# A change to a kernel

A Trainium2 kernel in Tile. Each change is traced through the code before it is run; then its result is given, and at the end why.

## The inputs

From the reference program:

~~~python
D_MODEL = 1024
BATCH = 1
SEQ = 1024
DEPTH = 1
DEC_BATCH = 1
DEC_SEQ = 64
PAST_LEN = 128
CHUNK = 64
PLE_DIM = 256
W_A = D_MODEL
N_BLOCKS_A = 16
BLOCK_A = W_A // N_BLOCKS_A
CONV_W = 4
LRU_C = 8.0
N_HEADS_B = 16
HEAD_DIM = 64
W_B = N_HEADS_B * HEAD_DIM
Q_BLOCK = 128
N_BRANCH = 2
D_IN_TOTAL = 2 * W_A + 4 * W_B + N_HEADS_B + N_BRANCH * D_MODEL
EPS = 1e-6
kernel_name = "hawk_fox_parallel_stream_step"
_drawn_inputs = setup_inputs
def setup_inputs(seed: int = 0) -> dict:
    key = jax.random.key(seed)
    ks = jax.random.split(key, 32)
    f32 = jnp.float32
    nrm = lambda k, shape, s=1.0: (jax.random.normal(k, shape, f32) * s)
    u_a = jax.random.uniform(ks[20], (DEPTH, W_A), f32, minval=0.9, maxval=0.999)
    a0 = u_a ** (1.0 / LRU_C)
    return {
        "x_prompt": nrm(ks[0], (BATCH, SEQ, D_MODEL)),
        "x_sample": nrm(ks[1], (DEC_BATCH, DEC_SEQ, D_MODEL)),
        "p_prompt": nrm(ks[2], (DEPTH, BATCH, SEQ, PLE_DIM)),
        "p_sample": nrm(ks[3], (DEPTH, DEC_BATCH, DEC_SEQ, PLE_DIM)),
        "cache_k": nrm(ks[4], (DEPTH, DEC_BATCH, PAST_LEN, N_HEADS_B, HEAD_DIM)),
        "cache_v": nrm(ks[5], (DEPTH, DEC_BATCH, PAST_LEN, N_HEADS_B, HEAD_DIM)),
        "cache_logf": jax.nn.log_sigmoid(3.0 + nrm(ks[6], (DEPTH, DEC_BATCH, PAST_LEN, N_HEADS_B))),
        "state_h": nrm(ks[7], (DEPTH, DEC_BATCH, W_A), 0.5),
        "state_conv": nrm(ks[8], (DEPTH, DEC_BATCH, CONV_W - 1, W_A)),
        "w_in": nrm(ks[9], (DEPTH, D_MODEL, D_IN_TOTAL), D_MODEL ** -0.5),
        "conv_w": nrm(ks[10], (DEPTH, CONV_W, W_A), 0.5),
        "conv_b": nrm(ks[11], (DEPTH, W_A), 0.01),
        "w_rg_a": nrm(ks[12], (DEPTH, N_BLOCKS_A, BLOCK_A, BLOCK_A), BLOCK_A ** -0.5),
        "b_rg_a": nrm(ks[13], (DEPTH, W_A), 0.01),
        "w_rg_x": nrm(ks[14], (DEPTH, N_BLOCKS_A, BLOCK_A, BLOCK_A), BLOCK_A ** -0.5),
        "b_rg_x": nrm(ks[15], (DEPTH, W_A), 0.01),
        "a_param": jnp.log(a0) - jnp.log1p(-a0),
        "b_f": 3.0 + nrm(ks[16], (DEPTH, N_HEADS_B), 0.5),
        "w_branch": nrm(ks[17], (DEPTH, N_BRANCH, W_A, D_MODEL), W_A ** -0.5),
        "w_o": nrm(ks[18], (DEPTH, D_MODEL, D_MODEL), D_MODEL ** -0.5),
        "g_pre": 1.0 + nrm(ks[19], (DEPTH, D_MODEL), 0.01),
        "g_post": 1.0 + nrm(ks[21], (DEPTH, D_MODEL), 0.01),
        "w_ple_gate": nrm(ks[22], (DEPTH, D_MODEL, D_MODEL), D_MODEL ** -0.5),
        "w_ple_proj": nrm(ks[23], (DEPTH, PLE_DIM, D_MODEL), PLE_DIM ** -0.5),
        "g_ple": 1.0 + nrm(ks[24], (DEPTH, D_MODEL), 0.01),
    }
def setup_inputs(seed=0):
    import zlib
    import numpy as np
    out = dict(_drawn_inputs(seed))
    spreads = {}
    factors = {'cache_logf': 14.419,
     'b_rg_a': 46.096,
     'b_rg_x': 42.548,
     'g_pre': 5.664,
     'g_post': 42.057,
     'g_ple': 64.0,
     'state_conv': 2.946,
     'conv_b': 5.969}
    for name, (base, spread) in spreads.items():
        noise = np.random.default_rng([zlib.crc32(name.encode()), seed]).standard_normal(out[name].shape)
        drawn = base * np.exp(spread * noise) if base else spread * noise
        out[name] = __import__('jax').numpy.asarray(drawn.astype(out[name].dtype))
    for name, factor in factors.items():
        out[name] = (out[name] * factor).astype(out[name].dtype)
    return out
~~~

## The kernel

This version passes the check below. Parts that the changes do not touch are left out, as marked.

~~~python
from collections import deque
import concourse.bass as bass
import concourse.tile as tile
from concourse import mybir
F32 = mybir.dt.float32
F32R = mybir.dt.float32r
AF = mybir.ActivationFunctionType
ALU = mybir.AluOpType
AX = mybir.AxisListType
P = 128
D = 1024
KT = D // P
SEQ = 1024
DEC = 64
T = SEQ + DEC
NBLK = SEQ // P
PAST = 128
NH = 16
HD = 64
NP = NH // 2
PLE = 256
EPS = 1e-6
NEG = -1e30
C_XA, C_GA, C_Q, C_K, C_V, C_GB, C_FL, C_MA, C_MB = (
    0, 1024, 2048, 3072, 4096, 5120, 6144, 6160, 7184)
CH = [(0, 364), (364, 364), (728, 360)]
VCH = [(0, 346), (346, 346), (692, 348)]
W_SC = 1092
GC = 364
LAT_S0, LAT_S1, LAT_T, LAT_V = 2500.0, 3200.0, 2500.0, 1500.0
AHEAD = 4000
GA_EARLY = (1, 3, 5)
LN1P = [1.0 / 15, 1.0 / 13, 1.0 / 11, 1.0 / 9, 1.0 / 7, 1.0 / 5, 1.0 / 3]
class Pool:
    def __init__(self, tc, **kw):
        self.guard = tc.tile_pool(**kw)
        self.pool = self.guard.__enter__()
    def tile(self, *a, **kw):
        return self.pool.tile(*a, **kw)
    def close(self):
        self.guard.__exit__(None, None, None)
def hybrid_step(tc, a, o):
    nc = tc.nc
    PSUM = bass.MemoryType.PSUM
    act, dve, pool, pe, sp = nc.scalar, nc.vector, nc.gpsimd, nc.tensor, nc.sync
    def sb(name, bufs=1, side=None):
        kw = {"side": side} if side else {}
        return Pool(tc, name=name, bufs=bufs, reuse_waits="tile", **kw)
    def ps(name, bufs=1):
        return Pool(tc, name=name, bufs=bufs, space=PSUM, reuse_waits="tile")
    def f(ap):
        return ap.bitcast(F32)
    def copy_act(out, in_, scale=1.0):
        act.activation(out=out, in_=in_, func=AF.Copy, scale=scale)
    def sub(eng, out, in0, in1):
        eng.tensor_tensor(out=out, in0=in0, in1=in1, op=ALU.subtract)
    dram = Pool(tc, name="dram", bufs=1, space=bass.MemoryType.DRAM)
    d_rows = dram.tile([NH, 6, SEQ], F32, name="d_rows")
    d_cs = dram.tile([2, NH, PAST + DEC], F32, name="d_cs")
    d_ma = dram.tile([KT, P, T], F32, name="d_ma")
    d_mb = dram.tile([KT, P, T], F32, name="d_mb")
    d_y = dram.tile([NP, P, T], F32, name="d_y")
    d_gb = dram.tile([KT, P, T], F32, name="d_gb")
    d_ga = dram.tile([KT, P, T], F32, name="d_ga")
    d_mix = dram.tile([KT, P, T], F32, name="d_mix")
    cst = sb("cst")
    warm = cst.tile([P, 1], F32, name="warm")
    dve.memset(warm[:, :], 1.0)
    act.activation(out=warm[:, :], in_=warm[:, :], func=AF.Sqrt)
    ident = cst.tile([P, P], F32, name="ident")
# ... lines 71 to 73 left out
    mask = cst.tile([P, P], F32, name="mask")
# ... lines 75 to 77 left out
    mask_s = cst.tile([P, PAST + DEC], F32, name="mask_s")
# ... lines 79 to 83 left out
    head_of = cst.tile([2, P], F32, name="head_of")
# ... lines 85 to 89 left out
    ones = cst.tile([P, PAST + DEC], F32, name="ones")
    pool.memset(ones[:, :], 1.0)
    vt = cst.tile([P, 96], F32, name="vt")
    sp4 = cst.tile([P, KT], F32, name="sp4")
    nsp8 = cst.tile([P, KT], F32, name="nsp8")
    fin = cst.tile([P, 8, KT], F32, name="fin")
    fl = cst.tile([P, NBLK + 1, NH], F32, name="fl")
    lp = cst.tile([P, NH], F32, name="lp")
    small = sb("small", bufs=4)
    def tiny(n, name, w=1, tag=None):
        return small.tile([P, w], F32, name=name, tag=tag or name)[:n, :]
    def rstd_of(ss, out, scale, tmp=None):
        n = ss.shape[0]
        v, y, t = tmp or [tiny(n, f"r_{c}") for c in "vyt"]
        dve.tensor_scalar(out=v, in0=ss, scalar1=scale, scalar2=EPS, op0=ALU.mult, op1=ALU.add)
        act.activation(out=y, in_=v, func=AF.Sqrt)
        dve.reciprocal(out=y, in_=y)
        dve.tensor_tensor(out=t, in0=y, in1=y, op=ALU.mult)
        dve.tensor_tensor(out=t, in0=t, in1=v, op=ALU.mult)
        dve.tensor_scalar(out=t, in0=t, scalar1=-0.5, scalar2=1.5, op0=ALU.mult, op1=ALU.add)
        dve.tensor_tensor(out=out, in0=y, in1=t, op=ALU.mult)
    def half_log1p_exp_neg_abs(pl, x, w, name):
        e, s, q = (pl.tile([P, w], F32, name=f"{name}_{k}")[:, :] for k in "esq")
# ... lines 113 to 123 left out
    def three(out, ah, al, bh, bl, start, stop):
        pe.matmul(out, ah, bh, start=start, stop=False)
        pe.matmul(out, ah, bl, start=False, stop=False)
        pe.matmul(out, al, bh, start=False, stop=stop)
    def passes(out, pairs):
        for i, ((ah, al), (bh, bl)) in enumerate(pairs):
            three(out, ah, al, bh, bl, i == 0, i == len(pairs) - 1)
    def passes_half(out, pairs):
        n = len(pairs)
        for i, (xhl, (bh, bl)) in enumerate(pairs):
            if i == 0:
                pe.matmul(out, xhl, bh, start=True, stop=False)
            pe.matmul(out[:DEC, :], xhl[:, :DEC], bl, start=False, stop=False)
            if i > 0:
                pe.matmul(out, xhl, bh, start=False, stop=(i == n - 1))
    def panel_steps(pl, wh, wl, xs, evac, chunks=CH):
        for c, (t0, n) in enumerate(chunks):
            acc = pl.tile([P, 512], F32, name="acc", tag="acc")
            for k in range(KT):
                three(acc[:, :n], wh[:, k, :], wl[:, k, :], xs[k][0][:, t0:t0 + n], xs[k][1][:, t0:t0 + n],
                      k == 0, k == KT - 1)
                if k == KT - 1:
                    evac(c, t0, n, acc[:, :n])
                yield
    def run(steps):
        for _ in steps:
            pass
# ... lines 151 to 168 left out
    def choose():
        if qk_left and may_project[0](qk_left[0]) and len(gates) <= n_gates - 2:
            p = qk_left.popleft()
            ks, qs_ = (w_in[:, c + p * P:c + (p + 1) * P] for c in (C_K, C_Q))
            return [(ks, ("k", p)), (qs_, ("q", p))]
        if gates:
            src, dst = gates.popleft()
            return [(src, ("r", dst))]
        if not qk_left and later:
            return [later.popleft()]
        return []
    def fetch(src, tag):
        raw = wpool.tile([P, KT, P], F32, name="wraw")
        tc.keep_in_program_order(sp.dma_start(raw[:, :, :], src.rearrange("(k p) n -> p k n", p=P)))
        ahead.append([tag, raw, None])
    chosen = deque()
    def look_ahead():
        while len(ahead) < 2:
            if not chosen:
                chosen.extend(choose())
            if not chosen:
                return
            fetch(*chosen.popleft())
    def split_next(eng):
        if ahead and ahead[0][2] is None:
            raw = ahead[0][1]
            wh = wpool.tile([P, KT, P], F32R, name="wh")
            wl = wpool.tile([P, KT, P], F32R, name="wl")
            copy_act(wh[:, :, :], raw[:, :, :])
            sub(eng, wl[:, :, :], raw[:, :, :], f(wh[:, :, :]))
            ahead[0][2] = (wh, wl)
    def panel(eng=None):
        look_ahead()
        if not ahead:
            return None
        split_next(eng or dve)
        tag, _, w = ahead.popleft()
        look_ahead()
        split_next(eng or dve)
        return tag, w
    def spill(dst, t0, n, z):
        s = wpool.tile([P, GC], F32, name="st")
        copy_act(s[:, :n], z)
        act.dma_start(dst[:, t0:t0 + n], s[:, :n])
    mm = ps("mm", bufs=2)
    xpool = sb("xpool")
    XH = [xpool.tile([P, 4, T], F32R, name=f"xh{g}") for g in range(2)]
    XL = [xpool.tile([P, 4, T], F32R, name=f"xl{g}") for g in range(2)]
# ... lines 217 to 220 left out
    g_pre = p1.tile([P, D], F32, name="g_pre")
    bf = p1.tile([P, NH], F32, name="bf")
    x_src = [(a["x_prompt"][b * P:(b + 1) * P, :], P, b * P) for b in range(NBLK)]
    x_src.append((a["x_sample"], DEC, SEQ))
    wvh = p1.tile([P, KT, 1040], F32R, name="wvh")
    wvl = p1.tile([P, KT, 1040], F32R, name="wvl")
    wf_raw = p1.tile([P, KT, NH], F32, name="wf_raw")
    xsl = p1.tile([P, KT, P], F32R, name="xsl")
    x_in = []
    x_nm = {}
    def load_x(b):
        src, n, _ = x_src[b]
        t = p1.tile([P, D], F32, name="x_in", tag="x_in", bufs=2)
        sp.dma_start(t[:n, :], src)
        x_in.append(t)
    def load_wv(k):
        raw = p1.tile([P, D], F32, name="wv_raw", tag="wv_raw", bufs=3)
        sp.dma_start(raw[:, :], w_in[k * P:(k + 1) * P, C_V:C_V + D])
        copy_act(wvh[:, k, :D], raw[:, :])
        sub(dve, wvl[:, k, :D], raw[:, :], f(wvh[:, k, :D]))
    def norm_x(b):
        _, n, t0 = x_src[b]
        x = x_in[b]
        xn = p1.tile([P, D], F32, name="xn", tag="xn", bufs=1)
        ss = tiny(n, "ss")
        act.activation(out=xn[:n, :], in_=x[:n, :], func=AF.Square, accum_out=ss)
        r = tiny(n, "r_r")
        rstd_of(ss, r, 1.0 / D)
        dve.scalar_tensor_tensor(out=xn[:n, :], in0=x[:n, :], scalar=r, in1=g_pre[:n, :],
                                 op0=ALU.mult, op1=ALU.mult)
        x_nm[b] = xn
    def turn_x(b):
        _, n, t0 = x_src[b]
        xn = x_nm.pop(b)
        for g in range(2):
            tp = p1t.tile([P, 4, P], F32, name="tp", tag="tp")
# ... lines 257 to 277 left out
    vec = p1.tile([96, P], F32, name="vec")
# ... lines 279 to 285 left out
    for b in range(NBLK + 1):
        _, n, t0 = x_src[b]
# ... lines 288 to 292 left out
        accs = [p1v.tile([P, 512], F32, name="vacc", tag="vacc") for _ in VCH]
        def weights(k, c):
            c0, w = VCH[c]
            return wvh[:, k, c0:c0 + w], wvl[:, k, c0:c0 + w]
        def evac_v(c):
# ... lines 298 to 300 left out
            v_sb = p1.tile([P, VCH[-1][1]], F32, name="v_sb", tag="v_sb", bufs=2)
            copy_act(v_sb[:n, :wv], acc[:n, :wv])
            if b == NBLK:
                lo = p1.tile([DEC, VCH[-1][1]], F32, name="v_lo", tag="v_lo", bufs=1)
# ... lines 305 to 311 left out
        if b == 0:
# ... lines 313 to 319 left out
            vt_p = p1t.tile([P, 4, P], F32, name="vt_p", tag="tp")
# ... lines 321 to 323 left out
        for c, (_, w) in enumerate(VCH):
# ... lines 325 to 337 left out
    tri = p1b.tile([P, P], F32, name="tri")
# ... lines 339 to 344 left out
    lf = p1b.tile([P, NBLK + 1, NH], F32, name="lf")
# ... lines 346 to 350 left out
    def gate_panel():
        (_, dst), w = panel()
        run(panel_steps(mm, *w, xs, lambda c, t0, n, z: spill(dst, t0, n, z)))
    gate_panel()
    nb = NBLK * NH
    cum_p = p1t.tile([P, 512], F32, name="cum_p", tag="tp")
    pe.matmul(cum_p[:, :nb], tri[:, :], lf2[:, :nb], start=True, stop=True)
    tot_p = p1v.tile([P, 512], F32, name="tot_p", tag="vacc")
    pe.matmul(tot_p[:, :nb], ones[:, :P], lf2[:, :nb], start=True, stop=True)
    cs_p = p1v.tile([P, 512], F32, name="cs_p", tag="vacc")
    pe.matmul(cs_p[:, :NH], tri[:, :], lp[:, :], start=True, stop=True)
    cs_p2 = p1v.tile([P, 512], F32, name="cs_p2", tag="vacc")
    pe.matmul(cs_p2[:DEC, :NH], ones[:, :DEC], lp[:, :], start=True, stop=False)
    pe.matmul(cs_p2[:DEC, :NH], tri[:DEC, :DEC], lf[:DEC, NBLK, :], start=False, stop=True)
    off = p1b.tile([P, NBLK, NH], F32, name="off")
# ... lines 366 to 368 left out
    cum = p1b.tile([P, NBLK, NH], F32, name="cum")
    cum2 = cum.rearrange("p b h -> p (b h)")
    dve.tensor_tensor(out=cum2, in0=cum_p[:, :nb], in1=off.rearrange("p b h -> p (b h)"), op=ALU.add)
    cs = p1b.tile([P, 2, NH], F32, name="cs")
# ... lines 373 to 375 left out
    for half in range(2):
        ct = p1t.tile([P, 512], F32, name="ct", tag="tp")
        for j in range(4):
            pe.transpose(ct[:NH, j * P:(j + 1) * P], cum[:, half * 4 + j, :], ident[:, :])
        cr = p1b.tile([NH, 6, 512], F32R, name="cr", tag="cr", bufs=2)
# ... lines 381 to 387 left out
    cs_t = p1t.tile([P, 512], F32, name="cs_t", tag="tp")
    pe.transpose(cs_t[:NH, :PAST], cs[:, 0, :], ident[:, :])
    pe.transpose(cs_t[:NH, PAST:PAST + DEC], cs[:DEC, 1, :], ident[:DEC, :DEC])
    cs_r = p1b.tile([NH, 2, PAST + DEC], F32, name="cs_r")
# ... lines 392 to 396 left out
    neg = p1b.tile([P, KT], F32, name="neg")
# ... lines 398 to 408 left out
    qs = p2.tile([P, P], F32, name="qs")
    pool.memset(qs[:, :], 0.0)
    diag = [tuple(p2.tile([P, 512], F32R, name=f"diag{i}{s}") for s in "hl") for i in range(2)]
# ... lines 412 to 418 left out
    def spent(ns):
        now[0] += ns
    def project_k(p):
        for j in range(2):
            h = 2 * p + j
            t = {n: p2.tile([P, SEQ], F32R, name=n, tag=n, bufs=3) for n in ("q1", "q2", "k1", "k2")}
# ... lines 425 to 427 left out
        k_t[p] = p2.tile([P, T], F32, name="k_t", tag="k_t", bufs=1)
        def evac(c, t0, n, z):
            m = min(n, SEQ - t0)
            copy_act(k_t[p][:, t0:t0 + n], z)
            for j in range(2):
                t, zj = heads[2 * p + j], z[j * HD:(j + 1) * HD, :m]
                copy_act(t["k1"][:HD, t0:t0 + m], zj)
                sub(dve, t["k2"][:HD, t0:t0 + m], zj, f(t["k1"][:HD, t0:t0 + m]))
            if c == len(CH) - 1:
                for j in range(2):
                    t = heads[2 * p + j]
                    sp.dma_start(f(t["k1"][HD:, :]), f(t["k1"][:HD, :]))
        return evac
    def project_q(p):
        def evac(c, t0, n, z):
            m = min(n, SEQ - t0)
            for j in range(2):
                t, zj = heads[2 * p + j], z[j * HD:(j + 1) * HD, :m]
                copy_act(t["q1"][:HD, t0:t0 + m], zj, HD ** -0.5)
                dve.scalar_tensor_tensor(out=t["q1"][HD:, t0:t0 + m], in0=zj, scalar=HD ** -0.5,
                                         in1=f(t["q1"][:HD, t0:t0 + m]), op0=ALU.mult, op1=ALU.subtract)
            if m < n:
                for j in range(2):
                    js = slice(j * HD, (j + 1) * HD)
                    copy_act(qs[js, js], z[js, m:n], HD ** -0.5)
            if c == len(CH) - 1:
                for j in range(2):
                    t = heads[2 * p + j]
                    sp.dma_start(f(t["q2"][:HD, :]), f(t["q1"][:HD, :]))
                qk_at[p] = now[0] + 5000.0
# ... lines 458 to 478 left out
    def load_v(p):
        raw = p2.tile([P, NBLK, P], F32, name="v_raw", tag="v_raw", bufs=1)
        sp.dma_start(raw[:, :, :], o["v_prompt"][:, p * P:(p + 1) * P].rearrange("(b q) d -> q b d", q=P))
        for j in range(2):
            vv = p2.tile([P, NBLK, 2, HD], F32R, name="vv", tag="vv", bufs=3)
            src = raw[:, :, j * HD:(j + 1) * HD]
            pool.tensor_copy(vv[:, :, 0, :], src)
            sub(pool, vv[:, :, 1, :], src, f(vv[:, :, 0, :]))
            heads_v[2 * p + j] = vv
    heads_v = {}
    smp = {}
    def load_sample(p):
        cols = slice(p * P, (p + 1) * P)
        L = PAST + DEC
        t = {n: p2.tile(s, F32, name=n, tag=n, bufs=1) for n, s in
             (("kc", [P, P]), ("vc", [P, P]), ("vn", [DEC, P]), ("ckr", [2, L]), ("cqr", [1, P]))}
        sp.dma_start(t["kc"][:, :], a["cache_k"][:, cols])
        sp.dma_start(t["vc"][:, :], a["cache_v"][:, cols])
        sp.dma_start(t["vn"][:, :], o["v_sample"][:, cols])
        sp.dma_start(t["ckr"][:, :], d_cs[1, 2 * p:2 * p + 2, :])
        sp.dma_start(t["cqr"].rearrange("o (h t) -> o h t", h=2), d_cs[0:1, 2 * p:2 * p + 2, PAST:])
        smp[p] = t
    def scores(h, q2, par, pr):
# ... lines 502 to 506 left out
        s = p2s.tile([P, 1024 if big else 512], F32, name="s2" if big else "s1", tag="s2" if big else "s1")
# ... lines 508 to 533 left out
    def turn(u, g, q2, pr):
        tp = p2t.tile([P, 512], F32, name="tp2", tag="tp2")
# ... lines 536 to 541 left out
        else:
            th = p2.tile([P, 512], F32R, name="th", tag="th", bufs=2)
            tl = p2.tile([P, 512], F32R, name="tl", tag="tl", bufs=2)
# ... lines 545 to 553 left out
    def values(u, g, h, q2):
        vv = heads_v[h]
        if g == 0:
            pvs[u] = p2v.tile([P, 512], F32, name="pv", tag="pv")
# ... lines 558 to 566 left out
        if g == q2:
            lo = p2.tile([HD, 256], F32, name="lo", tag="lo", bufs=1)
            y = p2.tile([HD, 256], F32, name="y", tag="y", bufs=2)
# ... lines 570 to 573 left out
    def keys_out(p, g):
        bs = range(4 * g, min(4 * g + 4, NBLK + 1))
        tp = p2t.tile([P, 512], F32, name="tpk", tag="tp2")
        st = p2.tile([P, 512], F32, name="k_st", tag="k_st", bufs=1)
# ... lines 578 to 589 left out
    LS = PAST + DEC
    def sample_keys(p):
        t = smp[p]
        t["ks"] = p2.tile([P, LS], F32, name="ks", tag="ks", bufs=1)
        tp = p2t.tile([P, 512], F32, name="tps", tag="tp2")
        pe.transpose(tp[:, :P], t["kc"][:, :], ident[:, :])
        spent(109.0)
        copy_act(t["ks"][:, :PAST], tp[:, :P])
        pool.tensor_copy(t["ks"][:, PAST:], k_t[p][:, SEQ:])
    def sample_scores(p):
        t = smp[p]
        s = p2s.tile([P, 512], F32, name="s1", tag="s1")
# ... lines 602 to 609 left out
        pr = t["pr"] = p2.tile([P, LS], F32, name="prs", tag="prs", bufs=1)
# ... lines 611 to 613 left out
    def sample_turn(p):
        t = smp[p]
        pr = t["pr"]
        tp = p2t.tile([P, 512], F32, name="tps2", tag="tp2")
        pe.transpose(tp[:, :P], pr[:, :PAST], ident[:, :])
        pe.transpose(tp[:DEC, P:2 * P], pr[:, PAST:], ident[:, :])
        spent(218.0)
        pt = t["pt"] = p2.tile([P, 2, P], F32, name="pts", tag="pts", bufs=1)
        copy_act(pt[:, 0, :], tp[:, :P])
        copy_act(pt[:DEC, 1, :], tp[:DEC, P:2 * P])
    def sample_values(p):
        t = smp.pop(p)
        pv = p2v.tile([P, 512], F32, name="pvs", tag="pv")
        pe.matmul(pv[:, :P], t["vc"][:, :], t["pt"][:, 0, :], start=True, stop=False)
        pe.matmul(pv[:, :P], t["vn"][:, :], t["pt"][:DEC, 1, :], start=False, stop=True)
        spent(440.0)
        ys = p2.tile([P, DEC], F32, name="ys", tag="ys", bufs=1)
        for j in range(2):
            js = slice(j * HD, (j + 1) * HD)
            dve.tensor_copy(ys[js, :], pv[js, js])
        sp.dma_start(d_y[p][:, SEQ:], ys[:, :])
    units = [(h, q2) for h in range(NH) for q2 in (0, 3, 1, 2)]
    U = len(units)
    UP = 8
# ... lines 638 to 682 left out
    def go(step):
        kind, x, i = step
        if kind == "s":
            h, q2 = units[x]
            big = q2 >= 2
            if i == 0:
                prs[x] = [p2.tile([P, 1024 if big else 512], F32, name="pb" if big else "pm",
# ... lines 690 to 724 left out
    def buffers_free(p):
        return p == 0 or all(x in done for x in (("s", UP * (p - 1) + 3, 1), ("ss", p - 1, 0), ("ko", p - 1, 2)))
# ... lines 727 to 730 left out
    while s_q or t_q or v_q:
# ... lines 732 to 740 left out
        elif not next(fill, False):
            at, best = min((r, i) for i, r in ((i, ready(q[0])) for i, q in enumerate((s_q, v_q, t_q)) if q)
                           if r is not None)
            now[0] = max(now[0], at)
# ... lines 745 to 748 left out
    p2.close()
    mm.close()
    mm = ps("mm8", bufs=5)
    ypool = sb("ypool", side="right")
    ya = [(ypool.tile([P, T], F32R, name=f"yah{k}"), ypool.tile([P, T], F32R, name=f"yal{k}")) for k in range(KT)]
    p3 = sb("p3")
    us, gws = {}, {}
    def cv(v, k):
        return vt[:, v + k:v + k + 1]
    def recur_in(k):
        raw = p3.tile([P, 2, P], F32, name="g_raw")
        gh = p3.tile([P, 2, P], F32R, name="g_h")
        gl = p3.tile([P, 2, P], F32R, name="g_l")
        pool.memset(raw[:, :, :], 0.0)
        for i, name in enumerate(("w_rg_a", "w_rg_x")):
            for j in range(2):
                js = slice(j * HD, (j + 1) * HD)
                sp.dma_start(raw[js, i, js], a[name][2 * k + j])
        xp = p3.tile([P, W_SC + 3], F32, name="xp")
        pool.memset(xp[:, 0:3], 0.0)
        pool.memset(xp[:, W_SC + 2:W_SC + 3], 0.0)
        hist = vt[:, V_HIST:V_HIST + 24].rearrange("p (j k) -> p j k", k=KT)
        pool.tensor_copy(xp[:, SEQ + 3:SEQ + 6], hist[:, :, k])
        def evac(c, t0, n, z):
            m = min(n, SEQ - t0)
            copy_act(xp[:, t0 + 3:t0 + 3 + m], z[:, :m])
            if m < n:
                copy_act(xp[:, SEQ + 6:SEQ + 6 + DEC], z[:, m:n])
        tag, w = panel()
        assert tag == ("x", k)
        run(panel_steps(mm, *w, xs, evac))
        copy_act(gh[:, :, :], raw[:, :, :])
        sub(pool, gl[:, :, :], raw[:, :, :], f(gh[:, :, :]))
        pool.tensor_copy(fin[:, 0:3, k], xp[:, SEQ:SEQ + 3])
        pool.tensor_copy(fin[:, 3:6, k], xp[:, W_SC - 1:W_SC + 2])
        u = p3.tile([P, W_SC], F32, name="u")
        dve.tensor_scalar(out=u[:, :], in0=xp[:, 0:W_SC], scalar1=cv(V_CW, k), scalar2=cv(V_CB, k),
                          op0=ALU.mult, op1=ALU.add)
        for tap in range(1, 4):
            dve.scalar_tensor_tensor(out=u[:, :], in0=xp[:, tap:tap + W_SC], scalar=cv(V_CW + tap * KT, k),
                                     in1=u[:, :], op0=ALU.mult, op1=ALU.add)
        uh = p3.tile([P, W_SC], F32R, name="uh")
        ul = p3.tile([P, W_SC], F32R, name="ul")
        copy_act(uh[:, :], u[:, :])
        sub(dve, ul[:, :], u[:, :], f(uh[:, :]))
        us[k], gws[k] = (u, uh, ul), (gh, gl)
    def recur(k):
        col = slice(k, k + 1)
        (u, uh, ul), (gh, gl) = us.pop(k), gws.pop(k)
        r = p3.tile([P, W_SC], F32, name="r")
        x = p3.tile([P, W_SC], F32, name="x")
        for i, (dst, bias) in enumerate(((r, V_BA), (x, V_BX))):
            for c in range(3):
                cs_ = slice(c * GC, (c + 1) * GC)
                acc = mm.tile([P, 512], F32, name="gacc", tag="acc")
                three(acc[:, :GC], gh[:, i, :], gl[:, i, :], uh[:, cs_], ul[:, cs_], True, True)
                act.activation(out=dst[:, cs_], in_=acc[:, :GC], func=AF.Sigmoid, bias=cv(bias, k))
        e = p3.tile([P, W_SC], F32, name="e")
        act.activation(out=e[:, :], in_=r[:, :], func=AF.Exp, scale=nsp8[:, col])
        act.activation(out=r[:, :], in_=r[:, :], func=AF.Tanh, scale=sp4[:, col])
        pool.tensor_tensor(out=x[:, :], in0=x[:, :], in1=u[:, :], op=ALU.mult)
        q = u
        act.activation(out=q[:, :], in_=r[:, :], func=AF.Sqrt)
        dve.scalar_tensor_tensor(out=r[:, :], in0=e[:, :], scalar=1.0, in1=r[:, :], op0=ALU.add, op1=ALU.mult)
        dve.tensor_scalar(out=r[:, :], in0=r[:, :], scalar1=-1.0, scalar2=1.0, op0=ALU.mult, op1=ALU.add)
        dve.scalar_tensor_tensor(out=q[:, :], in0=e[:, :], scalar=1.0, in1=q[:, :], op0=ALU.add, op1=ALU.mult)
        dve.tensor_tensor(out=x[:, :], in0=x[:, :], in1=q[:, :], op=ALU.mult)
        pool.memset(r[:, SEQ:SEQ + 3], 0.0)
        pool.tensor_copy(x[:, SEQ + 2:SEQ + 3], cv(V_H0, k))
        dve.tensor_tensor_scan(out=e[:, :], data0=r[:, :], data1=x[:, :], initial=0.0, op0=ALU.mult, op1=ALU.add)
        pool.tensor_copy(fin[:, 6, col], e[:, SEQ - 1:SEQ])
        pool.tensor_copy(fin[:, 7, col], e[:, W_SC - 2:W_SC - 1])
        states[k] = e
    states, silus = {}, {}
    def own_gate(k):
        sg = silus[k] = p3.tile([P, T], F32, name="sg")
        def evac(c, t0, n, z):
            c_ = slice(t0, t0 + n)
            act.activation(out=sg[:, c_], in_=z, func=AF.Sigmoid)
            dve.tensor_tensor(out=sg[:, c_], in0=z, in1=sg[:, c_], op=ALU.mult)
        if k in GA_EARLY:
            sp.dma_start(sg[:, :], d_ga[k])
            for t0, n in CH:
                s = wpool.tile([P, GC], F32, name="st")
                act.activation(out=s[:, :n], in_=sg[:, t0:t0 + n], func=AF.Sigmoid)
                dve.tensor_tensor(out=sg[:, t0:t0 + n], in0=s[:, :n], in1=sg[:, t0:t0 + n], op=ALU.mult)
            return
        tag, w = panel()
        assert tag == ("g", k)
        run(panel_steps(mm, *w, xs, evac))
    def recur_out(k):
        e, sg = states.pop(k), silus.pop(k)
        dve.tensor_tensor(out=sg[:, :SEQ], in0=e[:, :SEQ], in1=sg[:, :SEQ], op=ALU.mult)
        dve.tensor_tensor(out=sg[:, SEQ:], in0=e[:, SEQ + 3:SEQ + 3 + DEC], in1=sg[:, SEQ:], op=ALU.mult)
        copy_act(ya[k][0][:, :], sg[:, :])
        sub(dve, ya[k][1][:, :], sg[:, :], f(ya[k][0][:, :]))
    class Held:
        def __init__(self, want, tag, xs):
            got, self.w = panel()
            assert got == want
            self.xs = xs
            self.accs = [mm.tile([P, 512], F32, name=tag, tag=tag, **({"bufs": 3} if tag == "held" else {}))
                         for _ in CH]
        def part(self, ks, evac=None):
            for c, (t0, n) in enumerate(CH):
                for k in ks:
                    three(self.accs[c][:, :n], self.w[0][:, k, :], self.w[1][:, k, :],
                          self.xs[k][0][:, t0:t0 + n], self.xs[k][1][:, t0:t0 + n], k == 0, k == KT - 1)
                if evac:
                    evac(c, t0, n, self.accs[c][:, :n])
    recur_in(0)
    for k in range(KT - 1):
        recur_in(k + 1)
        recur(k)
        own_gate(k)
# ... lines 864 to 870 left out
    recur_out(k)
    first.append(Held(("a", 1), "acc", ya))
    first[1].part(range(k))
    p3.close()
    xpool.close()
    ybpool = sb("ybpool")
    yb = [tuple(ybpool.tile([P, T], F32R, name=f"yb{i}{k}") for i in "hl") for k in range(KT)]
    p4 = sb("p4", bufs=2)
    def branch_b(k):
        t = p4.tile([P, T], F32, name="yb_in")
        z = p4.tile([P, T], F32, name="gb_in")
        s = p4.tile([P, T], F32, name="gb_s", bufs=1)
        sp.dma_start(t[:, :], d_y[k])
        sp.dma_start(z[:, :], d_gb[k])
        act.activation(out=s[:, :], in_=z[:, :], func=AF.Sigmoid)
        pool.tensor_tensor(out=t[:, :], in0=t[:, :], in1=z[:, :], op=ALU.mult)
        dve.tensor_tensor(out=t[:, :], in0=t[:, :], in1=s[:, :], op=ALU.mult)
        h, l = yb[k]
        copy_act(h[:, :], t[:, :])
        sub(dve, l[:, :], t[:, :], f(h[:, :]))
    def gate_in(pl, src):
        g = pl.tile([P, T], F32, name="gate", tag="gate", bufs=2)
        sp.dma_start(g[:, :], src)
        act.activation(out=g[:, :], in_=g[:, :], func=AF.Sigmoid)
        return g
    g_next = gate_in(p4, d_ma[0])
    for of in range(KT):
# ... lines 898 to 900 left out
        def evac_a(c, t0, n, z):
            s = wpool.tile([P, GC], F32, name="st")
            dve.tensor_tensor(out=s[:, :n], in0=z, in1=g[:, t0:t0 + n], op=ALU.mult)
            sp.dma_start(d_mix[of][:, t0:t0 + n], s[:, :n])
# ... lines 905 to 911 left out
        if of == 2:
            ft_p = mm.tile([P, 512], F32, name="ft_p", tag="acc")
            pe.transpose(ft_p[:64, :P], fin.rearrange("p s k -> p (s k)"), ident[:, :])
            ft = p4.tile([64, P], F32, name="ft", bufs=1)
# ... lines 916 to 922 left out
    NQ = 4
    QW = D // NQ
# ... lines 925 to 927 left out
    mix = [tuple(mxpool.tile([P, T], F32R, name=f"mx{i}{of}") for i in "hl") for of in range(KT)]
    def mix_in(of):
        g = gate_in(p5, d_mb[of])
        m = p5.tile([P, T], F32, name="ma_in", tag="ma_in", bufs=2)
        sp.dma_start(m[:, :], d_mix[of])
        return g, m
    def quarter(pl, raws, src, q):
        wh = pl.tile([P, KT, QW], F32R, name="wqh", tag="wqh")
        wl = pl.tile([P, KT, QW], F32R, name="wql", tag="wql")
        for i in range(2):
            ks_ = slice(4 * i, 4 * i + 4)
            raw = raws.tile([P, KT, P], F32, name="wraw", tag="wraw", bufs=2).rearrange("p (k a) n -> p k (a n)", a=2)
            sp.dma_start(raw, src[4 * i * P:(4 * i + 4) * P, q * QW:(q + 1) * QW].rearrange("(k p) n -> p k n", p=P))
            copy_act(wh[:, ks_, :], raw)
            sub(dve, wl[:, ks_, :], raw, f(wh[:, ks_, :]))
        return wh, wl
    m_next = mix_in(0)
    wo = []
    for of in range(KT):
# ... lines 947 to 949 left out
        def evac_b(c, t0, n, z):
            s = wpool.tile([P, GC], F32, name="st")
            c_ = slice(t0, t0 + n)
            dve.tensor_tensor(out=s[:, :n], in0=z, in1=g[:, c_], op=ALU.mult)
            dve.tensor_tensor(out=s[:, :n], in0=s[:, :n], in1=ma_[:, c_], op=ALU.add)
            copy_act(mix[of][0][:, c_], s[:, :n])
            sub(dve, mix[of][1][:, c_], s[:, :n], f(mix[of][0][:, c_]))
        tag, w = panel()
        assert tag == ("b", of)
        if of == KT - 1:
            wo.append(quarter(wq0, wpool, a["w_o"], 0))
        run(panel_steps(mm, *w, yb, evac_b))
    p5.close()
    ybpool.close()
    wpool.close()
    hpool = sb("hpool")
    wq = sb("wq", bufs=3)
    tpool = sb("tpool")
    p6 = sb("p6")
    hs = [hpool.tile([P, D], F32, name=f"h{b}") for b in range(NBLK + 1)]
    ssq = hpool.tile([P, NBLK + 1, NQ], F32, name="ssq")
    pool.memset(ssq[DEC:, NBLK, :], 1.0)
    rs6 = hpool.tile([P, 4, NBLK + 1], F32, name="rs6")
    g_post = hpool.tile([P, D], F32, name="g_post")
    sp.dma_start(g_post[:, :], a["g_post"].partition_broadcast(P))
    wo.append(quarter(wq, p6, a["w_o"], 1))
    mxs = p6.tile([P, KT, P], F32R, name="mxs")
    for k in range(KT):
# ... lines 978 to 980 left out
    def turn_h(b, pl, psum):
        _, n, t0 = x_src[b]
        pin = pl.tile([P, PLE], F32, name="pe_in", tag="pe_in")
        sp.dma_start(pin[:n, :], a["p_prompt"][t0:t0 + n, :] if b < NBLK else a["p_sample"])
        th = pl.tile([P, 10, P], F32R, name="hth", tag="hth")
        tl = pl.tile([P, 10, P], F32R, name="htl", tag="htl")
        for g in range(3):
            ks_ = range(4 * g, min(4 * g + 4, 10))
            tp = psum.tile([P, 4, P], F32, name="tp7", tag="acc")
            for i, k in enumerate(ks_):
                src = hs[b][:n, k * P:(k + 1) * P] if k < KT else pin[:n, (k - KT) * P:(k - KT + 1) * P]
                pe.transpose(tp[:, i, :n], src, ident[:n, :n])
            k_ = slice(ks_[0], ks_[0] + len(ks_))
            t = tp[:, :len(ks_), :n]
            h, l = th[:, k_, :n], (tl[:, k_, :n] if n == P else th[:, k_, DEC:])
            copy_act(h, t)
            sub(dve, l, t, f(h))
        ops[b] = (th, tl)
    def rstd_post(b0, b1):
        v, y, t, r = (rs6[:, i, b0:b1] for i in range(4))
        dve.tensor_reduce(out=r, in_=ssq[:, b0:b1, :], axis=AX.X, op=ALU.add)
        rstd_of(r, r, 1.0 / D, (v, y, t))
    x_res = {}
    def load_res(b, pl):
        src, n, _ = x_src[b]
        x = x_res[b] = pl.tile([P, D], F32, name="x6", tag="x6")
        sp.dma_start(x[:n, :], src)
    def post_norm(b):
        n = x_src[b][1]
        hb, x = hs[b][:n, :], x_res.pop(b)
        dve.scalar_tensor_tensor(out=hb, in0=hb, scalar=rs6[:n, 3, b:b + 1], in1=g_post[:n, :],
                                 op0=ALU.mult, op1=ALU.mult)
        dve.tensor_tensor(out=hb, in0=hb, in1=x[:n, :], op=ALU.add)
    wg = []
    load_res(0, p6)
    for q in range(NQ):
        if q == 0:
            wo.append(quarter(wq, p6, a["w_o"], 2))
        elif q == 1:
            wo.append(quarter(wq, p6, a["w_o"], 3))
            wg.append(quarter(wq0, p6, a["w_ple_gate"], 0))
        else:
            wg.append(quarter(wq, p6, a["w_ple_gate"], q - 1))
        wh, wl = wo[q]
        qc = slice(q * QW, (q + 1) * QW)
        for b in range(NBLK + 1):
            _, n, t0 = x_src[b]
            acc = mm.tile([P, 512], F32, name="acc6", tag="acc")
            pairs = [(wh[:, k, :], wl[:, k, :]) for k in range(KT)]
            if n == P:
                passes(acc[:, :QW], [((mix[k][0][:, t0:t0 + n], mix[k][1][:, t0:t0 + n]), pairs[k])
                                     for k in range(KT)])
                dve.tensor_copy(hs[b][:, qc], acc[:, :QW])
            else:
                passes_half(acc[:, :QW], [(mxs[:, k, :], pairs[k]) for k in range(KT)])
                lo = p6.tile([DEC, QW], F32, name="lo6")
                copy_act(lo[:, :], acc[DEC:, :QW])
                dve.tensor_tensor(out=hs[b][:n, qc], in0=acc[:n, :QW], in1=lo[:, :], op=ALU.add)
            jk = p6.tile([P, QW], F32, name="junk", tag="junk", bufs=2)
            act.activation(out=jk[:n, :], in_=hs[b][:n, qc], func=AF.Square, accum_out=ssq[:n, b, q:q + 1])
            if q == NQ - 1:
                if b == 1:
                    rstd_post(0, 2)
                    post_norm(0)
                    load_res(1, p6)
                elif b == 4:
                    post_norm(1)
                    turn_h(0, tpool, mm)
    p6.close()
    mxpool.close()
    p7 = sb("p7", bufs=2)
    rstd_post(2, NBLK + 1)
    load_res(2, p7)
    load_res(3, p7)
    wg.append(quarter(wq, p7, a["w_ple_gate"], 3))
    g_ple = p7.tile([P, D], F32, name="g_ple", bufs=1)
    sp.dma_start(g_ple[:, :], a["g_ple"].partition_broadcast(P))
    pr_raw = p7.tile([P, 2, D], F32, name="pr_raw", bufs=1)
    wph = p7.tile([P, 2, D], F32R, name="wph", bufs=1)
    wpl = p7.tile([P, 2, D], F32R, name="wpl", bufs=1)
# ... lines 1061 to 1063 left out
    def product(b, acc, k0, pairs):
        th, tl = ops[b]
        _, n, _ = x_src[b]
        if n == P:
            passes(acc, [((th[:, k0 + k, :], tl[:, k0 + k, :]), w) for k, w in enumerate(pairs)])
            return acc
        passes_half(acc, [(th[:, k0 + k, :], w) for k, w in enumerate(pairs)])
        lo = p7.tile([DEC, QW], F32, name="lo7")
        copy_act(lo[:, :], acc[DEC:, :])
        dve.tensor_tensor(out=lo[:, :], in0=acc[:n, :], in1=lo[:, :], op=ALU.add)
        return lo
    for b in range(NBLK + 1):
        _, n, t0 = x_src[b]
        ple = p7.tile([P, D], F32, name="ple")
        pb = ple[:n, :]
        ss4 = p7.tile([P, NQ], F32, name="ss4")[:n, :]
        def gate_q(q):
            acc = mm.tile([P, 512], F32, name="acc7", tag="acc")
            z = product(b, acc[:, :QW], 0, [(wg[q][0][:, k, :], wg[q][1][:, k, :]) for k in range(KT)])
            act.activation(out=ple[:n, q * QW:(q + 1) * QW], in_=z[:n, :], func=AF.Sigmoid)
        def proj_q(q):
            qc = slice(q * QW, (q + 1) * QW)
            acc = mm.tile([P, 512], F32, name="acc7p", tag="acc")
            z = product(b, acc[:, :QW], KT, [(wph[:, k, qc], wpl[:, k, qc]) for k in range(2)])
            return lambda: dve.tensor_tensor(out=ple[:n, qc], in0=z[:n, :], in1=ple[:n, qc], op=ALU.mult)
        if b < NBLK:
            for q in range(NQ):
                gate_q(q)
                if q == 1:
                    if b + 2 <= NBLK:
                        post_norm(b + 2)
                        if b + 4 <= NBLK:
                            load_res(b + 4, p7)
                    turn_h(b + 1, p7, mm)
            for q in range(NQ):
                proj_q(q)()
            jk = p7.tile([P, D], F32, name="junk7", bufs=1)
            act.activation(out=jk[:n, :], in_=pb, func=AF.Square, accum_out=ss4[:, 0:1])
            ss = ss4[:, 0:1]
        else:
            for q in range(NQ):
                qc = slice(q * QW, (q + 1) * QW)
                times = proj_q(q)
                gate_q(q)
                times()
                jk = p7.tile([P, D], F32, name="junk7", bufs=1)
                act.activation(out=jk[:n, qc], in_=ple[:n, qc], func=AF.Square, accum_out=ss4[:, q:q + 1])
            ss = tiny(n, "ss")
            dve.tensor_reduce(out=ss, in_=ss4, axis=AX.X, op=ALU.add)
        r = tiny(n, "r_r")
        rstd_of(ss, r, 1.0 / D)
        parts = 1 if b < NBLK else 2
        for i in range(parts):
            c = slice(i * D // parts, (i + 1) * D // parts)
            dve.scalar_tensor_tensor(out=ple[:n, c], in0=ple[:n, c], scalar=r, in1=g_ple[:n, c],
                                     op0=ALU.mult, op1=ALU.mult)
            dve.tensor_tensor(out=ple[:n, c], in0=ple[:n, c], in1=hs[b][:n, c], op=ALU.add)
            sp.dma_start(o["y_prompt"][t0:t0 + n, c] if b < NBLK else o["y_sample"][:, c], ple[:n, c])
    order.__exit__(None, None, None)
    p7.close()
    tpool.close()
    wq.close()
    hpool.close()
    wq0.close()
    mm.close()
    small.close()
    cst.close()
    dram.close()
_VIEWS = {
    "x_prompt": (SEQ, D), "x_sample": (DEC, D), "p_prompt": (SEQ, PLE), "p_sample": (DEC, PLE),
    "cache_k": (PAST, D), "cache_v": (PAST, D), "cache_logf": (PAST, NH),
    "state_h": (KT, P), "state_conv": (3 * KT, P), "w_in": (D, 8208), "conv_w": (4 * KT, P),
# ... lines 1136 to 1139 left out
_OUTS = [
# ... lines 1141 to 1148 left out
def kernel(**inputs):
# ... lines 1150 to 1154 left out
    for name, shape in _VIEWS.items():
        x = _np.ascontiguousarray(inputs[name]).reshape(shape)
        arrays[f"in_{name}"] = x
        ins[name] = nc.dram_tensor(f"in_{name}", shape, mybir.dt.from_np(x.dtype), kind="ExternalInput").ap()
    for name, shape, _ in _OUTS:
        outs[name] = nc.dram_tensor(f"out_{name}", shape, F32, kind="ExternalOutput").ap()
# ... lines 1161 to 1165 left out
~~~

## The check

Each version is built for the chip and then run in the instruction-level simulator with its race detector on. The run must end, and the outputs must be finite and agree with the reference within bounds. A version can fail by a data race, a semaphore race, a deadlock, NaN or inf, wrong values, a read of memory that it has not written, or a refusal by the build. The simulator fills memory that was never written with NaN and refuses most reads of bytes that still belong to an earlier tile. Tile gives a tile its slot at its first write; tiles of one tag take their slots in the order in which the code first writes them, while other ready work may be reordered; a deadlock over slots is found when the kernel is built. The race detector takes semaphore waits and drains, with what follows from them, as order. Queue order serves between TensorE's matmuls and transposes, except in the row-tile case below; on another engine it does not order a compute instruction's write after an earlier compute instruction's read, whatever the distance. It also counts as data races, when nothing orders them, two engines on one PSUM bank and 32-partition quadrant, reads included; two matmuls from different row tiles of one tiling mode into one bank and quadrant; and two Pool instructions in which different Q7 cores both read or both write the same 16 partitions, the cores being counted from each operand's start partition. A wait on an engine's compute instruction covers its earlier compute instructions. Most reads of SBUF or PSUM bytes last written under another tensor's name are refused, padding included.

## Change 1, to the kernel above

~~~diff
--- before.py
+++ after.py
@@ -788,7 +788,7 @@
             dve.scalar_tensor_tensor(out=u[:, :], in0=xp[:, tap:tap + W_SC], scalar=cv(V_CW + tap * KT, k),
                                      in1=u[:, :], op0=ALU.mult, op1=ALU.add)
         uh = p3.tile([P, W_SC], F32R, name="uh")
-        ul = p3.tile([P, W_SC], F32R, name="ul")
+        ul = p3.tile([P, W_SC], F32R, name="ul", tag="ul")
         copy_act(uh[:, :], u[:, :])
         sub(dve, ul[:, :], u[:, :], f(uh[:, :]))
         us[k], gws[k] = (u, uh, ul), (gh, gl)
@@ -807,7 +807,7 @@
         act.activation(out=e[:, :], in_=r[:, :], func=AF.Exp, scale=nsp8[:, col])
         act.activation(out=r[:, :], in_=r[:, :], func=AF.Tanh, scale=sp4[:, col])
         pool.tensor_tensor(out=x[:, :], in0=x[:, :], in1=u[:, :], op=ALU.mult)
-        q = u
+        q = p3.tile([P, W_SC], F32, name="q", tag="ul")
         act.activation(out=q[:, :], in_=r[:, :], func=AF.Sqrt)
         dve.scalar_tensor_tensor(out=r[:, :], in0=e[:, :], scalar=1.0, in1=r[:, :], op0=ALU.add, op1=ALU.mult)
         dve.tensor_scalar(out=r[:, :], in0=r[:, :], scalar1=-1.0, scalar2=1.0, op0=ALU.mult, op1=ALU.add)
@@ -962,6 +962,7 @@
     p5.close()
     ybpool.close()
     wpool.close()
+    B7 = [0, NBLK] + list(range(1, NBLK))
     hpool = sb("hpool")
     wq = sb("wq", bufs=3)
     tpool = sb("tpool")
@@ -978,10 +979,14 @@
         for i in range(2):
             pool.tensor_copy(mxs[:, k, i * DEC:(i + 1) * DEC], f(mix[k][i][:, SEQ:]))
     ops = {}
+    pins = {}
+    def load_pin(b):
+        _, n, t0 = x_src[b]
+        pin = pins[b] = tpool.tile([P, PLE], F32, name="pe_in", tag="pe_in", bufs=2)
+        sp.dma_start(pin[:n, :], a["p_prompt"][t0:t0 + n, :] if b < NBLK else a["p_sample"])
     def turn_h(b, pl, psum):
-        _, n, t0 = x_src[b]
-        pin = pl.tile([P, PLE], F32, name="pe_in", tag="pe_in")
-        sp.dma_start(pin[:n, :], a["p_prompt"][t0:t0 + n, :] if b < NBLK else a["p_sample"])
+        n = x_src[b][1]
+        pin = pins.pop(b)
         th = pl.tile([P, 10, P], F32R, name="hth", tag="hth")
         tl = pl.tile([P, 10, P], F32R, name="htl", tag="htl")
         for g in range(3):
@@ -1013,6 +1018,8 @@
         dve.tensor_tensor(out=hb, in0=hb, in1=x[:n, :], op=ALU.add)
     wg = []
     load_res(0, p6)
+    load_pin(B7[0])
+    load_pin(B7[1])
     for q in range(NQ):
         if q == 0:
             wo.append(quarter(wq, p6, a["w_o"], 2))
@@ -1036,22 +1043,21 @@
                 lo = p6.tile([DEC, QW], F32, name="lo6")
                 copy_act(lo[:, :], acc[DEC:, :QW])
                 dve.tensor_tensor(out=hs[b][:n, qc], in0=acc[:n, :QW], in1=lo[:, :], op=ALU.add)
-            jk = p6.tile([P, QW], F32, name="junk", tag="junk", bufs=2)
+            jk = p6.tile([P, QW], F32, name="junk", tag="junk", bufs=1)
             act.activation(out=jk[:n, :], in_=hs[b][:n, qc], func=AF.Square, accum_out=ssq[:n, b, q:q + 1])
             if q == NQ - 1:
                 if b == 1:
                     rstd_post(0, 2)
                     post_norm(0)
-                    load_res(1, p6)
                 elif b == 4:
-                    post_norm(1)
                     turn_h(0, tpool, mm)
     p6.close()
     mxpool.close()
     p7 = sb("p7", bufs=2)
     rstd_post(2, NBLK + 1)
-    load_res(2, p7)
-    load_res(3, p7)
+    load_res(B7[1], p7)
+    load_res(B7[2], p7)
+    post_norm(B7[1])
     wg.append(quarter(wq, p7, a["w_ple_gate"], 3))
     g_ple = p7.tile([P, D], F32, name="g_ple", bufs=1)
     sp.dma_start(g_ple[:, :], a["g_ple"].partition_broadcast(P))
@@ -1072,11 +1078,11 @@
         copy_act(lo[:, :], acc[DEC:, :])
         dve.tensor_tensor(out=lo[:, :], in0=acc[:n, :], in1=lo[:, :], op=ALU.add)
         return lo
-    for b in range(NBLK + 1):
+    for i7, b in enumerate(B7):
         _, n, t0 = x_src[b]
         ple = p7.tile([P, D], F32, name="ple")
-        pb = ple[:n, :]
-        ss4 = p7.tile([P, NQ], F32, name="ss4")[:n, :]
+        pb, hb = ple[:n, :], hs[b][:n, :]
+        y_out = o["y_prompt"][t0:t0 + n, :] if b < NBLK else o["y_sample"]
         def gate_q(q):
             acc = mm.tile([P, 512], F32, name="acc7", tag="acc")
             z = product(b, acc[:, :QW], 0, [(wg[q][0][:, k, :], wg[q][1][:, k, :]) for k in range(KT)])
@@ -1086,39 +1092,46 @@
             acc = mm.tile([P, 512], F32, name="acc7p", tag="acc")
             z = product(b, acc[:, :QW], KT, [(wph[:, k, qc], wpl[:, k, qc]) for k in range(2)])
             return lambda: dve.tensor_tensor(out=ple[:n, qc], in0=z[:n, :], in1=ple[:n, qc], op=ALU.mult)
-        if b < NBLK:
+        ss, r = tiny(n, "ss"), tiny(n, "r_r")
+        if i7 < NBLK:
             for q in range(NQ):
                 gate_q(q)
                 if q == 1:
-                    if b + 2 <= NBLK:
-                        post_norm(b + 2)
-                        if b + 4 <= NBLK:
-                            load_res(b + 4, p7)
-                    turn_h(b + 1, p7, mm)
+                    if i7 + 2 <= NBLK:
+                        post_norm(B7[i7 + 2])
+                        load_pin(B7[i7 + 2])
+                        if i7 + 3 <= NBLK:
+                            load_res(B7[i7 + 3], p7)
+                    turn_h(B7[i7 + 1], p7, mm)
             for q in range(NQ):
                 proj_q(q)()
             jk = p7.tile([P, D], F32, name="junk7", bufs=1)
-            act.activation(out=jk[:n, :], in_=pb, func=AF.Square, accum_out=ss4[:, 0:1])
-            ss = ss4[:, 0:1]
-        else:
-            for q in range(NQ):
-                qc = slice(q * QW, (q + 1) * QW)
-                times = proj_q(q)
-                gate_q(q)
-                times()
-                jk = p7.tile([P, D], F32, name="junk7", bufs=1)
-                act.activation(out=jk[:n, qc], in_=ple[:n, qc], func=AF.Square, accum_out=ss4[:, q:q + 1])
-            ss = tiny(n, "ss")
-            dve.tensor_reduce(out=ss, in_=ss4, axis=AX.X, op=ALU.add)
-        r = tiny(n, "r_r")
+            act.activation(out=jk[:n, :], in_=pb, func=AF.Square, accum_out=ss)
+            rstd_of(ss, r, 1.0 / D)
+            dve.scalar_tensor_tensor(out=pb, in0=pb, scalar=r, in1=g_ple[:n, :], op0=ALU.mult, op1=ALU.mult)
+            dve.tensor_tensor(out=pb, in0=pb, in1=hb, op=ALU.add)
+            sp.dma_start(y_out, pb)
+            continue
+        pg = p7.tile([P, D], F32, name="junk7", bufs=1)
+        ss4 = p7.tile([P, NQ], F32, name="ss4")
+        times = []
+        for q in range(NQ):
+            times.append(proj_q(q))
+        for q in range(NQ):
+            qc = slice(q * QW, (q + 1) * QW)
+            gate_q(q)
+            times[q]()
+            pool.tensor_tensor(out=pg[:n, qc], in0=ple[:n, qc], in1=g_ple[:n, qc], op=ALU.mult)
+            sq = p7.tile([P, QW], F32, name="lo7s", bufs=1)
+            dve.tensor_tensor_reduce(out=sq[:n, :], in0=ple[:n, qc], in1=ple[:n, qc], scale=1.0, scalar=0.0,
+                                     op0=ALU.mult, op1=ALU.add, accum_out=ss4[:n, q:q + 1])
+        act.activation(out=warm[:, :], in_=warm[:, :], func=AF.Sqrt)
+        dve.tensor_reduce(out=ss, in_=ss4[:n, :], axis=AX.X, op=ALU.add)
         rstd_of(ss, r, 1.0 / D)
-        parts = 1 if b < NBLK else 2
-        for i in range(parts):
-            c = slice(i * D // parts, (i + 1) * D // parts)
-            dve.scalar_tensor_tensor(out=ple[:n, c], in0=ple[:n, c], scalar=r, in1=g_ple[:n, c],
-                                     op0=ALU.mult, op1=ALU.mult)
-            dve.tensor_tensor(out=ple[:n, c], in0=ple[:n, c], in1=hs[b][:n, c], op=ALU.add)
-            sp.dma_start(o["y_prompt"][t0:t0 + n, c] if b < NBLK else o["y_sample"][:, c], ple[:n, c])
+        for i in range(2):
+            c = slice(i * D // 2, (i + 1) * D // 2)
+            dve.scalar_tensor_tensor(out=ple[:n, c], in0=pg[:n, c], scalar=r, in1=hb[:, c], op0=ALU.mult, op1=ALU.add)
+            sp.dma_start(y_out[:, c], ple[:n, c])
     order.__exit__(None, None, None)
     p7.close()
     tpool.close()
~~~

### Trace

1. Hunks in order.
- H1: `ul` gets the explicit `tag="ul"` in pool `p3`, shape `[P, W_SC]` F32R.
- H2: `q = u` becomes a new tile `q`, `[P, W_SC]` F32, in `p3` with `tag="ul"`.
- H3: `B7 = [0, 8, 1, 2, ..., 7]`, the new block order.
- H4: new `load_pin`, tag `pe_in` in `tpool` with `bufs=2`; `turn_h` pops `pins`.
- H5: `load_pin(0)` and `load_pin(8)` before the `w_o` loop.
- H6: tag `junk` goes from 2 slots to 1; `load_res(1, p6)` and `post_norm(1)` are removed; `load_res(8)`, `load_res(1)`, `post_norm(8)` are added in `p7`.
- H7: the last loop runs over `B7`; `hb`, `y_out` are named; `ss4` moves.
- H8: new prefetch indices; the last trip issues four `proj_q` first (tag `acc` in `mm`); new tiles `pg` (named `junk7`), `ss4`, `sq`; new `tensor_tensor_reduce`, a Pool multiply, a `Sqrt` on `warm`.

2. H1 alone. The default tag is the tile's name, here `ul`, so the explicit tag changes no slot. The slot count comes from `p3 = sb("p3")` with `def sb(name, bufs=1, side=None)`. Neither `ul` nor `q` passes `bufs`. Tag `ul` therefore has one slot of 1092 × 4 = 4368 bytes per partition; `q` is the same size, so no space is added.

3. H2: who holds the slot, in code order? The driver lines are:
`recur_in(0)`; `for k in range(KT - 1):` `recur_in(k + 1)`, `recur(k)`, `own_gate(k)`.
First writes under tag `ul`, in the order the code writes them:
- ul₀, by `sub(dve, ul[:, :], u[:, :], f(uh[:, :]))` in `recur_in(0)`;
- ul₁, same line in `recur_in(1)`;
- q₀, by `act.activation(out=q[:, :], in_=r[:, :], func=AF.Sqrt)` in `recur(0)`;
- ul₂, q₁, ul₃, q₂, and so on.
With one slot: ul₁ waits for the release of ul₀, q₀ for the release of ul₁.

4. What releases each tile? ul₀ is read by `three(acc[:, :GC], gh[:, i, :], gl[:, i, :], uh[:, cs_], ul[:, cs_], True, True)` in `recur(0)`; these six groups need only u₀-side tiles and `acc` slots, so ul₀ can be released. ul₁ is released by the same matmuls in `recur(1)`. So q₀ must wait until the gate matmuls of `recur(1)` have run.

5. Can ul₁ be written without q₀? ul₁ reads u₁ and uh₁. u₁ is `p3.tile([P, W_SC], F32, name="u")`, also one slot, and waits for the release of u₀. Before the change u₀ lived through `q = u`; now its last reader is `pool.tensor_tensor(out=x, in0=x, in1=u)` in `recur(0)`, which needs only x₀. So u₁, uh₁ and ul₁ can all be written early. This link holds no cycle.

6. Can the matmuls of `recur(1)` all finish without q₀? They form six groups into `mm.tile(..., name="gacc", tag="acc")`, with `mm = ps("mm8", bufs=5)`. Groups 0 to 2 are evacuated by `act.activation(out=dst[:, cs_], in_=acc[:, :GC], func=AF.Sigmoid, ...)` into r₁, groups 3 to 5 into x₁. Tag `r` has one slot: r₁ needs r₀ released. r₀ is read by the `Sqrt` that first writes q₀, and later by the scan `data0=r[:, :]`. So r₁ waits for q₀. Likewise x₁ waits for x₀, which is read in `dve.tensor_tensor(out=x, in0=x, in1=q)`, again after q₀. None of the six groups of `recur(1)` can be evacuated before q₀ is written.

7. Count of `acc` slots. Five slots, six groups. At best every other `acc` user between the two calls is gone: the groups of `recur(0)` are evacuated, the panel of `recur_in(2)` is evacuated into `xp`, the panel of `own_gate(0)` into `sg`. Groups 0 to 4 of `recur(1)` then take the five banks and hold them, since their evacuations wait on r₁ and x₁. Group 5 (i = 1, c = 2) reads `ul[:, 728:1092]` of ul₁ in `pe.matmul(out, ah, bl, start=False, stop=False)` and has no slot. The cycle is: q₀ waits for ul₁ release → group 5 of `recur(1)` → an `acc` slot → evacuation of group 0 into r₁ → r₀ release → the `Sqrt` that writes q₀. No reordering opens it, because each edge is a slot or data dependency. Lines 864 to 870 are left out; other `acc` tiles there could only hold more slots. This is a slot deadlock on trip k = 0, found when the kernel is built.

8. H4/H5, tag `pe_in`, two slots. Writes: pin0, pin8, then `load_pin(B7[i7+2])` = 1, 2, ..., 7 on i7 = 0..6. pin1 takes the slot of pin0, freed by `turn_h(0, tpool, mm)` in the `w_o` loop. On i7 = 1, `load_pin(2)` needs the slot of pin8, freed by `turn_h(8)` on i7 = 0. Pops: 0, then `B7[i7+1]` = 8, 1, ..., 7 on i7 = 0..7; each key was loaded earlier. This rotation closes.

9. H6, tag `x6` in `p7`, two slots. Loads 8, 1; `post_norm(8)` frees one; i7 = 0: `post_norm(1)`, `load_res(2)`; i7 = 3: `post_norm(4)`, loaded on i7 = 2 as `B7[5]` = 4; i7 = 5 loads `B7[8]` = 7; i7 = 6: `post_norm(7)`. `rs6[:, 3, 1]` comes from `rstd_post(0, 2)`, column 8 from `rstd_post(2, 9)` just before `post_norm(8)`. `turn_h(B7[i7+1])` always follows that block's `post_norm`. With `junk` at one slot, each `Square` waits only for the previous `Square` on ScalarE.

10. H8, block 8 on i7 = 1, n = 64. `lo7` has two slots; each `proj_q(q)()` is consumed at once, each `gate_q` result by its sigmoid. Slices `pb`, `g_ple[:n, :]`, `hb` all cover partitions 0 to 63, which the earlier writes fill.

11. H8, last trip, b = 7, n = 128. Four `acc7p` tiles hold four of five `acc` slots; `gate_q(0)` takes the fifth, its sigmoid frees it, `times[0]` frees another. That fits. `times[q]` has one PSUM input. The Pool multiply has `ple`, `g_ple`, `pg` all in SBUF from partition 0; the Trainium skill, "PSUM — Partial Sum Buffer", bars GpSimd from PSUM, and none of these is there. All four quarters of `pg` and columns of `ss4` are written before the final reads; r·pg + hb equals the old formula. The Trainium skill does not say whether a `tensor_tensor_reduce` builder accepts these arguments; a refusal while tracing would come before scheduling. `warm` holds 1.0 from the opening lines, so its `Sqrt` is finite.

12. Weighing. Steps 8 to 10 close. Step 11 leaves one possible refusal resting on unknown builder behaviour. Step 7 gives a cycle from printed lines alone, certain on every schedule: one `ul` slot, one `r` slot, five `acc` slots against six groups. It ranks first. The forecast is a deadlock over slots, reported at build time.

Verdict before the run: it deadlocks (chance of passing: 3 in 100).

### Result

The version deadlocked.

~~~text
DeadlockException: Deadlock detected!
Tile g_raw_10741 (needed by I-10744, InstMemset from kernel.py::762) is waiting for a slot of tag 'g_raw' (without tag= or offset=, a tile's tag is its name) of pool 'p3' (bufs=1); all of that tag's slots are held by g_raw_10569.
Tile sg_10726 (needed by I-10727, InstDMACopy from kernel.py::830) is waiting for a slot of tag 'sg' (without tag= or offset=, a tile's tag is its name) of pool 'p3' (bufs=1); all of that tag's slots are held by sg_10477.
Tile g_h_10570 (needed by I-10666, InstActivation from kernel.py::54) is waiting for a slot of tag 'g_h' (without tag= or offset=, a tile's tag is its name) of pool 'p3' (bufs=1); all of that tag's slots are held by g_h_10321.
Tile xp_10749 (needed by I-10750, InstMemset from kernel.py::768) is waiting for a slot of tag 'xp' (without tag= or offset=, a tile's tag is its name) of pool 'p3' (bufs=1); all of that tag's slots are held by xp_10577.
Tile q_10466 (needed by I-10467, InstActivation from kernel.py::811) is waiting for a slot of tag 'ul' of pool 'p3' (bufs=1); all of that tag's slots are held by ul_10427.
Tile r_10679 (needed by I-10685, InstActivation from kernel.py::805) is waiting for a slot of tag 'r' (without tag= or offset=, a tile's tag is its name) of pool 'p3' (bufs=1); all of that tag's slots are held by r_10430.
Tile x_10680 (needed by I-10700, InstActivation from kernel.py::805) is waiting for a slot of tag 'x' (without tag= or offset=, a tile's tag is its name) of pool 'p3' (bufs=1); all of that tag's slots are held by x_10431.
Tile u_10670 (needed by I-10671, InstTensorScalarPtr from kernel.py::785) is waiting for a slot of tag 'u' (without tag= or offset=, a tile's tag is its name) of pool 'p3' (bufs=1); all of that tag's slots are held by u_10421.
[cut]
~~~

## Trying a fix

Step 7 found this cycle: `q_10466` waits for `ul_10427`, while `r_10679` waits behind `r_10430` and `x_10680` behind `x_10431`, one slot each; the message is cut. The repair can give `q` a one-slot tag free of `recur(1)`'s matmuls: `xp` is one.

~~~diff
--- before.py
+++ after.py
@@ -808,5 +808,5 @@
         act.activation(out=r[:, :], in_=r[:, :], func=AF.Tanh, scale=sp4[:, col])
         pool.tensor_tensor(out=x[:, :], in0=x[:, :], in1=u[:, :], op=ALU.mult)
-        q = p3.tile([P, W_SC], F32, name="q", tag="ul")
+        q = p3.tile([P, W_SC], F32, name="q", tag="xp")
         act.activation(out=q[:, :], in_=r[:, :], func=AF.Sqrt)
         dve.scalar_tensor_tensor(out=r[:, :], in0=e[:, :], scalar=1.0, in1=r[:, :], op0=ALU.add, op1=ALU.mult)
~~~

The order becomes xp0, xp1, q0, xp2, q1. xp1 is released by the `fin` copies and the taps into u1, which need u0 released by the Pool multiply, not q0; q0 is released by `x * q`. `q` needs 4368 bytes against 4380 for `xp`, so no space is added. The remaining risk is a hidden fault in the last phase, chiefly `tensor_tensor_reduce` or slot order; the recounted rotations close, so passing is likely. Chance of passing: 85 in 100.

The patched version passed the check.

The run confirms that with `q` under tag `xp` the cycle is gone in the build and no fault shows in the simulator; the patched version was not run on a chip. It cures the fault, and the rest of the change stays. It adds two slot waits: `q` of `recur(k)` waits for the taps of `recur_in(k + 1)`, and the following `xp` for `x * q`. A tag of its own would also have kept `q` clear of `ul`, but it would need 4368 more bytes per partition. `tag="ul"` on `ul` now does nothing. The last-phase hunks passed only together, so none is proven alone. The printed lines show no other place to mend.

## Why change 1 failed

A one-slot tag serves tiles in the order of their first writes. Tag `ul` has one slot by `p3 = sb("p3")` with `bufs=1`, and the driver calls `recur_in(k + 1)` before `recur(k)`, so ul₁ stands ahead of q₀. Releasing ul₁ takes all six gate groups of `recur(1)`, but their results go to r₁ and x₁, whose slots r₀ and x₀ hold until q₀ has been written. Five `acc` slots cannot hold six groups. The release of the tile ahead must not depend, through slots or data, on the first write of the tile that joins the tag. The same call order stood in the kernel before the change, where `q = u` took no slot.

On a chip. The build stops while the instructions are being ordered, so no program exists and nothing reaches a chip.

The trace in hindsight. Step 7 decided it, on the write order of step 3 and the blocked `r` and `x` slots of step 6. The `acc` link, five slots against six groups, rests on printed code; the printed part of the message does not show it. Step 7 touched left-out lines without depending on them. Step 11's doubt over `tensor_tensor_reduce` is settled for the build: the patched version keeps that call. It also keeps the rotations of steps 8 to 10, which pass in the simulator. The trace named no second fault, and the run showed none.

To carry over. When a change puts a new tile under an existing tag, list that tag's first writes in call order across loop trips, prefetching calls included. For each wait, check whether releasing the holder needs a slot or a value that comes only after the waiting tile is written.
